# A change to a kernel

A Trainium2 kernel in Tile. Each change is traced through the code before it is run; then its result is given, and at the end why.

## The inputs

From the reference program:

~~~python
D_MODEL = 2048
BATCH = 1
SEQ = 256
DEPTH = 2
GRID_W = 64
CTX_LEN = 256
N_MIXERS = 3
EXPAND = 2
D_BRANCH = EXPAND * D_MODEL
FNET_GROUPS = 16
FNET_GROUP_DIM = D_BRANCH // FNET_GROUPS
ATTN_HEAD_DIM = 64
ATTN_Q_HEADS = D_BRANCH // ATTN_HEAD_DIM
ATTN_KV_HEADS = 8
ATTN_GROUP = ATTN_Q_HEADS // ATTN_KV_HEADS
WINDOW = 128
ATTN_BLOCK = 128
ROPE_BASE = 10000.0
GMLP_CHUNK = 128
GMLP_GROUPS = 16
GMLP_GROUP_DIM = D_BRANCH // GMLP_GROUPS
EPS = 1e-6
NEG_INF = -1e30
kernel_name = 'hybrid_fnet_swa_gmlp_prefix_dit'
_drawn_inputs = setup_inputs
def setup_inputs(seed: int = 0) -> dict:
    key = jax.random.key(seed)
    ks = jax.random.split(key, 18)
    n_of = [len(range(m, DEPTH, N_MIXERS)) for m in range(N_MIXERS)]
    kvw2 = 2 * ATTN_KV_HEADS * ATTN_HEAD_DIM
    def nrm(k, shape, s):
        return jax.random.normal(k, shape, jnp.float32) * s
    return {
        'x': nrm(ks[0], (BATCH, SEQ, D_MODEL), 1.0),
        'c': nrm(ks[1], (BATCH, D_MODEL), 1.0),
        'ctx': nrm(ks[2], (BATCH, CTX_LEN, D_MODEL), 1.0),
        'c_ctx': nrm(ks[3], (D_MODEL,), 1.0),
        'norm_g': 1.0 + nrm(ks[4], (DEPTH, D_MODEL), 0.02),
        'ada_w': nrm(ks[5], (DEPTH, D_MODEL, 3 * D_MODEL), 0.5 * D_MODEL ** -0.5),
        'ada_b': nrm(ks[6], (DEPTH, 3 * D_MODEL), 0.02),
        'w_out': nrm(ks[7], (DEPTH, D_BRANCH, D_MODEL), D_BRANCH ** -0.5),
        'fnet_w_in': nrm(ks[8], (n_of[0], D_MODEL, 2 * D_BRANCH), D_MODEL ** -0.5),
        'fnet_w_mix': nrm(ks[9], (n_of[0], FNET_GROUPS, FNET_GROUP_DIM, FNET_GROUP_DIM), FNET_GROUP_DIM ** -0.5),
        'attn_w_in': nrm(ks[10], (n_of[1], D_MODEL, 2 * D_BRANCH + kvw2), D_MODEL ** -0.5),
        'attn_sink': nrm(ks[11], (n_of[1], ATTN_Q_HEADS), 0.5),
        'gmlp_w_in': nrm(ks[12], (n_of[2], D_MODEL, 3 * D_BRANCH), D_MODEL ** -0.5),
        'gmlp_w_s': nrm(ks[13], (n_of[2], GMLP_GROUPS, GMLP_CHUNK, GMLP_CHUNK), GMLP_CHUNK ** -0.5),
        'gmlp_b_s': 1.0 + nrm(ks[14], (n_of[2], GMLP_GROUPS, GMLP_CHUNK), 0.02),
        'gmlp_ln_g': 1.0 + nrm(ks[15], (n_of[2], D_BRANCH), 0.02),
        'gmlp_ln_b': nrm(ks[16], (n_of[2], D_BRANCH), 0.02),
        'final_g': 1.0 + nrm(ks[17], (D_MODEL,), 0.02),
    }
def setup_inputs(seed=0):
    import zlib
    import numpy as np
    out = dict(_drawn_inputs(seed))
    spreads = {}
    factors = {'ctx': 4.084, 'norm_g': 8.0, 'ada_b': 4.499, 'attn_sink': 8.0, 'final_g': 2.823}
    for name, (base, spread) in spreads.items():
        noise = np.random.default_rng([zlib.crc32(name.encode()), seed]).standard_normal(out[name].shape)
        drawn = base * np.exp(spread * noise) if base else spread * noise
        out[name] = __import__('jax').numpy.asarray(drawn.astype(out[name].dtype))
    for name, factor in factors.items():
        out[name] = (out[name] * factor).astype(out[name].dtype)
    return out
~~~

## The kernel

This version passes the check below. Parts that the changes do not touch are left out, as marked.

~~~python
from contextlib import ExitStack, contextmanager, nullcontext
import numpy as np
import concourse.bass as bass
import concourse.tile as tile
from concourse import bass_isa, mybir
from concourse._compat import with_exitstack
from concourse.masks import make_identity
F32 = mybir.dt.float32
F32R = mybir.dt.float32r
F16 = mybir.dt.float16
BF16 = mybir.dt.bfloat16
AF = mybir.ActivationFunctionType
ALU = mybir.AluOpType
AX = mybir.AxisListType
P = 128
D = 2048
KT = D // P
DB = 4096
NB = DB // P
# ... lines 20 to 26 left out
def tile_dit(ctx: ExitStack, tc: tile.TileContext, a: dict, out: bass.AP):
    nc = tc.nc
    V, S, PE, GP = nc.vector, nc.scalar, nc.tensor, nc.gpsimd
    const = ctx.enter_context(tc.tile_pool(name="const", bufs=1))
    rawp = ctx.enter_context(tc.tile_pool(name="raw", bufs=3))
    wsp = ctx.enter_context(tc.tile_pool(name="ws", bufs=6))
    actp = ctx.enter_context(tc.tile_pool(name="act", bufs=33))
    pp = ctx.enter_context(tc.tile_pool(name="ps", bufs=8, space=bass.MemoryType.PSUM))
    dram = ctx.enter_context(tc.tile_pool(name="dram", bufs=1, space=bass.MemoryType.DRAM))
    def psum():
        return pp.tile([P, 512], F32, tag="ps", name="ps")
    def raw(src, q=None):
        t = rawp.tile([P, D], F32, tag="raw", name="raw")
        n = src.shape[-1]
        last_dma[0] = (q or nc.sync).dma_start(t[:, :n], src).ins
        return t
    last_dma = [None]
    def act(dt=F32, n=512):
        return actp.tile([P, n], dt, tag="act", name="act")
# ... lines 46 to 50 left out
    def split(h, l, src, eng=V):
        last_cast[0] = S.copy(h, src).ins
        last_sub[0] = eng.tensor_tensor(l, src, h.bitcast(F32), op=ALU.subtract).ins
    def half_split(t, i):
        h = wsp.tile([P, 1024], F32R, tag="ws", name="wh")
        l = wsp.tile([P, 1024], F32R, tag="ws", name="wl")
        split(h, l, t[:, i * 1024 : (i + 1) * 1024])
        return h, l
    def ws_split(t):
        return [half_split(t, i) for i in range(2)]
    def mm3(o, wh, wl, xh, xl, start, stop):
        PE.matmul(o, wh, xh, start=start, stop=False)
        PE.matmul(o, wh, xl, start=False, stop=False)
        return PE.matmul(o, wl, xh, start=False, stop=stop).ins
    def rsqrt(pool, src, w, tag, ahead=None, high=None):
# ... lines 66 to 68 left out
        if ahead is None:
            V.tensor_scalar(v, src, 1.0 / D, EPS, op0=ALU.mult, op1=ALU.add)
        else:
            V.tensor_scalar(v, ahead, 1.0 / D, EPS, op0=ALU.mult, op1=ALU.add)
            V.scalar_tensor_tensor(v, src, 1.0 / D, v, op0=ALU.mult, op1=ALU.add).ins
        pow_end[0] = GP.tensor_tensor(r, v, mhalf[:, 0:w], op=ALU.pow).ins
        V.tensor_tensor(t, r, r, op=ALU.mult)
        V.scalar_tensor_tensor(t, t, -0.5, v, op0=ALU.mult, op1=ALU.mult)
        if high is not None:
            V.scalar_tensor_tensor(high, t, 1.5, r, op0=ALU.add, op1=ALU.mult)
        V.scalar_tensor_tensor(r, t, 1.5, r, op0=ALU.add, op1=ALU.mult)
# ... lines 80 to 87 left out
    def bcast_rows(r4, dst):
        o = psum()
# ... lines 90 to 92 left out
    gs0 = const.tile([P, KT, 2], F32, name="gs0")
    sh0 = const.tile([P, KT, 2], F32, name="sh0")
    gt0 = const.tile([P, KT, 2], F32, name="gt0")
    gs1 = const.tile([P, KT, 2], F32, name="gs1")
    sh1 = const.tile([P, KT, 2], F32, name="sh1")
    gt1 = const.tile([P, KT, 1], F32, name="gt1")
    cc = cload("cc", [P, KT, 2], nc.sync)
    adab = cload("adab", [P, 2, 3, KT, 2], nc.scalar)
    ng = cload("ng", [P, 2, KT, 2], nc.scalar)
    S.activation(cc, cc, AF.Silu)
    fold_end = [None]
    def load_uh(g, kh, ld=raw, *until):
        return ld(a["wu"][g, kh], *until)[:, : 8 * 2 * 127].rearrange("p (k s c) -> p k s c", k=8, s=2)
    def fold_uh(v, g, kh):
        m = wsp.tile([P, 8, 127], F32, tag="ws", name="wm")
        fold_end[0] = V.tensor_tensor(m, v[:, :, 0, :], v[:, :, 1, :], op=ALU.subtract).ins
# ... lines 109 to 116 left out
            nc.gpsimd.dma_start(out=v[:, :, 0, :], in_=b, accum_op=ALU.add)
        return v[:, :, 0, :], m
    def split_part(nm, t):
        l = wfp.tile([P, 8, 127], F32R, tag="wf", name=f"w{nm}l")
        h = wfp.tile([P, 8, 127], F32R, tag="wf", name=f"w{nm}h")
        split(h, l, t)
        return h, l
    def split_uh(v, m):
        return {"m": split_part("m", m), "p": split_part("p", v)}
    lay0 = ctx.enter_context(ExitStack())
    adap = lay0.enter_context(tc.tile_pool(name="ada", bufs=1))
    def small(tag, dt=F32, bufs=4):
        return adap.tile([P, 1], dt, tag=tag, name=tag, bufs=bufs)
    def squares(dump, src, col, scale=1.0):
        sq_ins[0] = S.activation(dump, src, AF.Square, scale=scale, accum_out=col).ins
    def total(col):
# ... lines 133 to 140 stand in the diff
            S.activation(d, d, AF.Copy, scale=down)
        return u, d
    sq_ins = [None]
    def split16(h, l, src, up):
        last_cast[0] = S.activation(h, src, AF.Copy, scale=up).ins
        last_sub[0] = V.scalar_tensor_tensor(l, src, up, h, op0=ALU.mult, op1=ALU.subtract).ins
    def half16():
        return wsp.tile([P, D], F16, tag="ws", name="w16")
    r_bc = adap.tile([P, 512], F32, name="r_bc")
    c32 = adap.tile([P, KT, 32], F32, name="c32")
    GP.memset(c32, 0.0)
    V.tensor_copy(c32[:, :, 0:2], cc)
    hx = []
    us = ctx.enter_context(ExitStack())
    sta = ctx.enter_context(ExitStack())
    std = ctx.enter_context(ExitStack())
    sx = sta.enter_context(tc.tile_pool(name="sx", reuse_waits="tile", bufs=1))
    with tc.tile_pool(name="st", reuse_waits="tile", bufs=1, side="right") as st:
        xn = [sx.tile([P, D], F32, name=f"xn{t}") for t in range(4)]
# ... lines 160 to 163 left out
        f0 = st.tile([P, KT, 2], F32, name="f0")
        sh16 = st.tile([P, KT, 2], F32, name="sh16")
        dump = st.tile([P, D], F32, tag="raw2", name="dump", bufs=2)
        sxd = std.enter_context(tc.tile_pool(name="sxd", reuse_waits="tile", bufs=1, side="right"))
# ... lines 168 to 171 left out
        for t in range(4):
# ... lines 173 to 175 left out
            V.tensor_scalar(dh[:, t], dm[:, t % 2], rr[:, t : t + 1], None, op0=ALU.mult)
            V.scalar_tensor_tensor(dl[:, t], dm[:, t % 2], rr[:, t : t + 1], dh[:, t].bitcast(F32), op0=ALU.mult, op1=ALU.subtract)
        ring = [["raw", -1] for _ in range(3)] + [["raw2", -1], ["raw2", 0]] + [["raw3", -1] for _ in range(2)]
        def raw_st(src, until, slots=7, kind=None):
            slot = min([r for r in ring[:slots] if kind in (None, r[0])], key=lambda r: r[1])
            slot[1] = until
            if slot[0] == "raw":
                return raw(src)
            t = (st if slot[0] == "raw2" else sxd).tile([P, D], F32, tag=slot[0], name=slot[0], bufs=2)
            nc.sync.dma_start(t[:, : src.shape[-1]], src)
# ... lines 186 to 188 left out
        def pe_next():
            with tc.issue_after(pe_end[0]) if pe_end[0] else nullcontext():
# ... lines 191 to 194 left out
        def ada_tile(i):
            nb, which, kg = i // 8, 1 - i // 4 % 2, i % 4
            t = raw_st(a["awp"][which, nb, kg], i / 2)
            if kg == 0:
                oa[0] = psum()
            for j in range(4):
                with pe_next():
                    r = PE.matmul(oa[0][j * 32 : (j + 1) * 32, :], c32[:, kg * 4 + j, :], t[:, j * 512 : (j + 1) * 512], start=kg == 0, stop=kg == 3)
            pe_end[0] = r.ins
        def ada_rows():
            rows = st.tile([P, 512], F32, tag="rows", name="rows")
            rows_end[0] = S.copy(rows, oa[0]).ins
            return rows
        def ada_fin(nb, which, rows):
            o2 = psum()
# ... lines 210 to 212 left out
            pe_end[0] = r.ins
            kq = slice(nb * 4, nb * 4 + 4)
            dst = (sh0, gs0)[which][:, kq, :]
            V.tensor_reduce(dst, o2.rearrange("p (a j s) -> p a s j", a=4, j=4)[:, :, 0:2, :], axis=AX.X, op=ALU.add)
            V.tensor_tensor(dst, dst, adab[:, 0, which, kq], op=ALU.add)
            if which:
                V.scalar_tensor_tensor(dst, dst, 1.0, ng[:, 0, kq], op0=ALU.add, op1=ALU.mult)
        def fix_f0(nb):
            kq = slice(nb * 4, nb * 4 + 4)
            V.tensor_scalar(sh16[:, kq], sh0[:, kq], 16.0, None, op0=ALU.mult)
            V.tensor_tensor(f0[:, kq], f0[:, kq], gs0[:, kq], op=ALU.mult)
            V.tensor_tensor(f0[:, kq], f0[:, kq], sh16[:, kq], op=ALU.add)
            for k in range(nb * 4, nb * 4 + 4):
                h, l = hx[k]
                V.tensor_copy(h[:, :, 0], f0[:, k, :])
                f0_end[0] = V.tensor_tensor(l[:, :, 0], f0[:, k, :], h[:, :, 0].bitcast(F32), op=ALU.subtract).ins
        xs, od = {}, {}
        def x_split(nb, ss_=(0, 1)):
            for s in ss_:
                hl = [wsp.tile([P, 1024], F32R, tag="ws", name=n_) for n_ in ("xh", "xl")]
                for t in range(2):
                    h, l = (w[:, t * 512 : (t + 1) * 512] for w in hl)
                    x = xn[s * 2 + t][:, nb * 512 : (nb + 1) * 512]
                    if nb:
                        split(h, l, x)
# ... lines 238 to 241 left out
        def dft_unit(k, ss_=(0, 1)):
            nb, j = k // 4, k % 4
            if k not in od:
                od[k] = psum()
            q = slice(j * P, (j + 1) * P)
# ... lines 247 to 271 left out
        def u_step(g, nm, k):
# ... lines 273 to 281 left out
            wh, wl = wu[g][k // 8][nm]
# ... lines 283 to 291 left out
        for g, nm, k in (
            (0, "m", 0), (0, "p", 0), (0, "m", 4), (1, "m", 0), (0, "p", 4), (1, "p", 0), (1, "m", 4), (0, "s", 0), (1, "p", 4), (0, "s", 4),
            (0, "m", 8), (1, "m", 8), (0, "p", 8), (1, "p", 8), (0, "s", 8), (2, "m", 0), (2, "m", 4), (0, "m", 12), (1, "m", 12),
            (2, "m", 8), (2, "m", 12), (2, "p", 0), (2, "p", 4), (2, "p", 8), (0, "p", 12), (0, "s", 12), (1, "p", 12), (2, "p", 12),
        ):
            fill += [(g, nm, k + i) for i in range(4)]
        def fill_pe(n):
            for _ in range(n):
                g, nm, k = fill.pop(0)
# ... lines 301 to 355 left out
        wfp = us.enter_context(tc.tile_pool(name="wfp", reuse_waits="tile", bufs=8))
# ... lines 357 to 367 left out
        ua = us.enter_context(tc.tile_pool(name="ua", reuse_waits="tile", bufs=2))
# ... lines 369 to 398 left out
        mk = cload("mk", [96, G], nc.scalar, adap)
        wsr = wsp.tile([P, 512], F32, tag="ws", name="wsr")
        nc.scalar.dma_start(wsr, a["wsp"])
        ada_fin(*pend.pop())
        fix_f0(1)
        with tc.issue_after(rows_end[0]), tc.issue_after(f0_end[0]):
# ... lines 405 to 408 left out
        with tc.issue_after(last_sub[0]):
# ... lines 410 to 412 left out
        split(ch, cl, cst)
        spw = wsp.tile([P, 1024], F32R, tag="ws", name="spw")
        sph, spl = spw[:, 0:512], spw[:, 512:1024]
        split(sph, spl, wsr)
# ... lines 417 to 426 left out
        with pe_next(), tc.issue_after(f0_end[0]):
# ... lines 428 to 430 left out
        with tc.issue_after(scale_end[0]):
# ... lines 432 to 436 left out
        with tc.issue_after(scale_act[0]):
# ... lines 438 to 445 left out
        with tc.issue_after(f0_end[0]):
            wu[1][1]["p"] = split_part("p", raws[1, 1][0])
        def split_ws(nm, t):
            l = wsp.tile([P, 8, 127], F32R, tag="ws", name=f"w{nm}l")
            h = wsp.tile([P, 8, 127], F32R, tag="ws", name=f"w{nm}h")
            split(h, l, t)
            return h, l
        def fold_2(kh, nm):
            v = v2[kh]
            if nm == "p":
# ... lines 456 to 458 left out
            fold_end[0] = V.tensor_tensor(m, v[:, :, 0, :], v[:, :, 1, :], op=ALU.subtract).ins
# ... lines 460 to 467 left out
        with tc.issue_after(f0_end[0]):
            m2 = fold_2(0, "m")
        ada_tile(27)
        v2.append(load_uh(2, 1, raw_st, 20, 5, "raw2"))
        rows = ada_rows()
        with tc.issue_after(rows_end[0]):
            wu[2][0]["m"] = split_ws("m", m2)
        fill_pe(2)
        with tc.issue_after(fold_end[0]):
            ada_fin(3, 1, rows)
        for k in range(12, KT):
            with tc.issue_after(last_sub[0]):
# ... lines 480 to 483 left out
        with tc.issue_after(scale_end[0]):
            m2 = fold_2(1, "m")
        with tc.issue_after(fold_end[0]):
            fold_2(0, "p")
        wu[2][1]["m"] = split_ws("m", m2)
        with tc.issue_after(last_sub[0]):
            fold_2(1, "p")
        fill_pe(6)
        ada_tile(30)
        fill_pe(4)
        ada_tile(31)
        rows = ada_rows()
        for kh in range(2):
            wu[2][kh]["p"] = split_part("p", v2[kh][:, :, 0, :])
        fill_pe(4)
        ada_fin(3, 0, rows)
        fix_f0(3)
        fill_pe(len(fill))
    w4 = adap.tile([P, 4], F32, name="w4")
    hsc = adap.tile([P, 2, KT, 2], F32, name="hsc")
    hq = [small("hq") for _ in range(3)]
# ... lines 505 to 511 stand in the diff
    up = us.enter_context(tc.tile_pool(name="up", reuse_waits="tile", bufs=2))
    ft_end = [None] * 3
    evacs = []
    @contextmanager
    def after_evac(g):
        with tc.issue_after(evacs[g][0]), tc.issue_after(evacs[g][1]):
            yield
    asp = up.tile([96, 2, 130], F32R, name="asp", bufs=1)
    for g in range(G):
        if g == 2:
            mix0 = ft_end[0]
        if g == 3:
            with tc.issue_after(f0_end[0]):
                f3 = [fold_uh(load_uh(g, kh), g, kh) for kh in range(2)]
            w = [split_uh(*f3[0]), {"m": split_part("m", f3[1][1])}]
            with tc.issue_after(ft_end[0]), tc.issue_after(ft_end[2]):
                w[1]["p"] = split_part("p", f3[1][0])
            mix1 = ft_end[0]
        elif g == 4:
            w = []
            for kh in range(2):
                with tc.issue_after((mix0, mix1)[kh]):
                    v, m = fold_uh(load_uh(g, kh), g, kh)
                    w.append({"m": split_part("m", m)})
                    if kh == 0:
                        w[0]["p"] = split_part("p", v)
        elif g > 4:
            with tc.issue_after(evacs[g - 2][1]):
                f3 = [fold_uh(load_uh(g, kh), g, kh) for kh in range(2)]
            w = [{"m": split_part("m", f3[0][1])}]
            v = f3[1][0]
        else:
            w = wu[g]
        if g == 0:
            am = []
            for i in range(2):
                mh = up.tile([P, 2, P], F32R, name=f"mh{i}", bufs=1)
                ml = up.tile([P, 2, P], F32R, name=f"ml{i}", bufs=1)
                for z in (mh, ml):
                    S.activation(z[:, :, 0], ident[:, 0:2], AF.Copy, scale=0.0)
                am.append((mh, ml))
        if g == 1:
            pqh, pql, sp = m1
        elif g > 2:
            pqh, pql, sp = load_m(g)
# ... lines 557 to 563 stand in the diff
        if g > 4:
            with tc.issue_after(m_end[2]):
                w.append({"m": split_part("m", f3[1][1])})
                w[0]["p"] = split_part("p", f3[0][0])
        if g > 3:
            with after_evac(g - 1), tc.issue_after(m_end[0]), tc.issue_after(m_end[1]):
                w[1]["p"] = split_part("p", v)
        oa = {} if g > 2 else ou[g]
        def part(xs, ks=range(KT)):
            for nm, c0, c1 in xs:
                if nm not in oa:
                    oa[nm] = psum()[0:127, 0 : 2 * (c1 - c0)].rearrange("p (s j) -> p s j", s=2)
            for k in ks:
                for nm, c0, c1 in xs:
                    wh, wl = w[k // 8][nm]
                    h, l = hx[k]
                    r = mm3(oa[nm], wh[:, k % 8, :], wl[:, k % 8, :], h[:, :, c0:c1], l[:, :, c0:c1], k == 0, k == KT - 1)
            return r
        if g == 2:
            with tc.issue_after(f0_end[0]), tc.issue_after(pe_end[0]):
# ... lines 584 to 586 left out
        elif g == G - 1:
            part(parts, range(2))
            mix()
            part(parts, range(2, KT))
        if g == 0:
            ov = ou[0]["s"]
            S.copy(asp[0:32], ov)
            asp_end = [S.copy(asp[64:96], ov).ins]
            pqh, pql, sp = m0
            asp_end.append(V.tensor_tensor(asp[32:64], ov, asp[0:32].bitcast(F32), op=ALU.subtract).ins)
        mh, ml = am[g % 2]
        split(mh[0:127, :, 1:128], ml[0:127, :, 1:128], oa["m"][:, :, 1:128])
# ... lines 599 to 602 left out
        ph = up.tile([127, 2, 130], F32R, tag="aph", name="aph")
        pl = up.tile([127, 2, 130], F32R, tag="apl", name="apl")
        split(ph, pl, oa["p"])
        evacs.append((last_cast[0], last_sub[0]))
        def mix(g=g, mh=mh, ml=ml, ph=ph, pl=pl, pqh=pqh, pql=pql, sp=sp):
            for db in range(2):
                q = slice(db * P, (db + 1) * P)
                q2 = slice(GD + db * P, GD + (db + 1) * P)
                gs_ = psum()
                gv = gs_[:, 0:256].rearrange("p (s j) -> p s j", s=2)
                mm3(gv, pqh[0:127, q2], pql[0:127, q2], mh[0:127], ml[0:127], True, True)
                gc = psum()
                gcv = gc[:, 0:260].rearrange("p (s j) -> p s j", s=2)
                PE.matmul(gcv, sp[:, q], asp, start=True, stop=False)
                mm3(gcv, pqh[0:127, q], pql[0:127, q], ph, pl, False, True)
                gsb = up.tile([P, 2, P], F32, tag="gsb", name="gsb")
                S.copy(gsb, gv)
                ft = up.tile([P, 2, N], F32, tag="ft", name="ft")
                V.tensor_tensor(ft[:, :, 0:128], gcv[:, :, 0:128], gsb, op=ALU.subtract)
                ft_end[0] = V.tensor_tensor(ft[:, :, 129:256], gcv[:, :, 1:128], gsb[:, :, 1:128], op=ALU.add).ins
                if g == G - 3:
                    ft_end[1] = ft_end[0]
                ft_end[2] = S.copy(ft[:, :, 128:129], gcv[:, :, 128:129]).ins
                (nc.gpsimd if 0 < g < G - 2 else nc.scalar).dma_start(fd[g * 2 + db], ft.rearrange("p s j -> p (s j)"))
# ... lines 627 to 629 left out
    def ada_done(i):
        layer, which, dst = ((0, 2, gt0), (1, 1, gs1), (1, 0, sh1), (1, 2, gt1))[i]
# ... lines 632 to 634 left out
        if (layer, which) == (1, 1):
            V.scalar_tensor_tensor(dst, dst, 1.0, ng[:, 1], op0=ALU.add, op1=ALU.mult)
    def ada_jobs():
        for pieces in ((0,), (1, 2, 3)):
            for kh in range(2):
                cb = adap.tile([P, 2, 1024], F32, tag="cb", name="cb")
                with tc.issue_after(hs_end[2]):
                    nc.gpsimd.dma_start(cb, a["crow"][:, kh].broadcast_to([P, 2, 1024]))
                with tc.issue_after(hs_end[1]):
                    S.activation(cb, cb, AF.Silu)
                for i in pieces:
                    for fg in range(8):
                        w = ada_raw(a["adw"][i, kh, fg])
                        for f in range(2):
                            wf = w[:, f * 1024 : f * 1024 + 1024]
                            for s in range(2 if i < 3 else 1):
                                V.tensor_tensor_reduce(junk, wf, cb[:, s], 1.0, 0.0, ALU.mult, ALU.add, acc[:, i, kh, fg * 2 + f, s : s + 1])
                        if kh == 1 and fg == 7:
                            ada_done(i)
                        yield
        while True:
            yield
    ada = ada_jobs()
# ... lines 658 to 670 stand in the diff
            hl = act(F16, 1024)
            for s in range(2):
                q = slice(s * N, (s + 1) * N)
                t, h, l = xt[:, q], hl[:, q], hl[:, 512 + s * N : 512 + (s + 1) * N]
                with tc.issue_after(ft_end[1]):
                    V.scalar_tensor_tensor(t, t, hsc[:, 0, k, s : s + 1], r_bc[:, q], op0=ALU.mult, op1=ALU.mult)
# ... lines 677 to 800 stand in the diff
        o = psum()
        for j in range(4):
            PE.transpose(o[:, j * P : (j + 1) * P], x1[c * 4 + j][:, tb * P : (tb + 1) * P], ident)
# ... lines 804 to 812 stand in the diff
    r4h = const.tile([P, 4], F32R, name="r4h")
    r4l = const.tile([P, 4], F32R, name="r4l")
    r4 = rsqrt(const, ssum[1], 4, "q", ssum[0], r4h)
    V.tensor_tensor(r4l, r4, r4h.bitcast(F32), op=ALU.subtract)
    r_bc1 = act()
    with tc.issue_after(st_end[0]):
        o = psum()
        PE.transpose(o[0:KT, 0:P], gt1.rearrange("p k s -> p (k s)"), ident)
        gr = const.tile([KT, P], F32, name="gr")
        S.copy(gr, o[0:KT, 0:P])
        with tc.issue_after(pow_end[0]):
            nc.gpsimd.dma_start(gated.rearrange("o (k p) -> (o k) p", p=P), gr)
        for c, tb in ((0, 0), (0, 1), (1, 0), (1, 1), (2, 0)):
            x1_turn(tb, c)
    r_ps = [psum()[:, 0:N] for _ in range(2)]
    for t in range(4):
        for i, rp in enumerate((r4h, r4l)):
            bc_end = PE.matmul(r_ps[t // 2][:, t % 2 * P : (t % 2 + 1) * P], rp[:, t : t + 1].broadcast_to([P, P]), identr, start=i == 0 and t % 2 == 0, stop=i == 1 and t % 2 == 1).ins
    with tc.issue_after(bc_end):
        x1_turn(1, 2)
    lay0.close()
    l1c = ctx.enter_context(tc.tile_pool(name="l1c", reuse_waits="tile", bufs=1))
# ... lines 835 to 838 left out
    V.tensor_scalar(nsink, sink, -1.0, None, op0=ALU.mult)
    V.tensor_scalar(sink, sink, -float(np.log(PS)), None, op0=ALU.add)
    def roped(dst, src, tb, pool, tag="rt", eng=V):
        t2 = pool.tile([P, 512], F32, tag=tag, name="rt")
        sv = src.rearrange("p (h d) -> p h d", d=64)
        eng.tensor_tensor(dst.rearrange("p (h d) -> p h d", d=64), sv, rope[:, 0, tb, :].unsqueeze(1).broadcast_to([P, 8, 64]), op=ALU.mult)
        s4 = src.rearrange("p (h a t i) -> p h a t i", a=2, t=2, i=16)
        t4 = t2.rearrange("p (h a t i) -> p h a t i", a=2, t=2, i=16)
        sn = rope[:, 1, tb, :].rearrange("p (a t i) -> p a t i", a=2, t=2)
        for t in range(2):
            eng.tensor_tensor(t4[:, :, :, t, :], s4[:, :, :, 1 - t, :], sn[:, :, t, :].unsqueeze(1).broadcast_to([P, 8, 2, 16]), op=ALU.mult)
        eng.tensor_tensor(dst, dst, t2, op=ALU.add)
    with tc.tile_pool(name="h1", reuse_waits="tile", bufs=16) as h1p:
# ... lines 852 to 854 left out
        with tc.tile_pool(name="kvp", reuse_waits="tile", bufs=2) as kvp:
            hc1 = []
            oner = kvp.tile([P, P], F32R, name="oner", bufs=1)
            S.activation(oner, ident, AF.Identity, bias=1.0, scale=0.0)
            for k in range(KT):
# ... lines 860 to 862 left out
                for s, h in ((0, hx), (1, hc)):
                    q = slice(s * N, (s + 1) * N)
                    V.scalar_tensor_tensor(t[:, q], x1[k][:, q], gs1[:, k, s : s + 1], r_bc1[:, q] if k else r_ps[s], op0=ALU.mult, op1=ALU.mult)
                    a_ = S.activation(h[:, 0:N], t[:, q], AF.Identity, bias=sh1[:, k, s : s + 1]).ins
                    if s == 0:
                        a_end = a_
                    e = V.scalar_tensor_tensor(h[:, N : 2 * N], t[:, q], sh1[:, k, s : s + 1], h[:, 0:N].bitcast(F32), op0=ALU.add, op1=ALU.subtract).ins
                if k == 0:
                    h_end = [e] + [S.copy(r_bc1[:, i * N : (i + 1) * N], r_ps[i]) for i in range(2)]
                    with tc.issue_after(bc_end), tc.issue_after(a_end):
                        x1_turn(0, 3)
                        x1_turn(1, 3)
                hx1.append(hx)
                hc1.append(hc)
            o = [[psum() for _ in range(2)] for _ in range(4)]
            for kg in range(8):
                with tc.issue_after(h_end[0]), tc.issue_after(sq_end[0]):
                    w = ws_split(raw(a["wkv"][kg])) if kg else [w0, half_split(wr, 1)]
                for j in range(2):
                    k = kg * 2 + j
                    wh, wl = w[j]
                    for tb in range(4):
                        h = (hx1, hc1)[tb // 2][k]
                        c = (tb % 2) * P
                        for kv in range(2):
                            q = slice(kv * 512, (kv + 1) * 512)
                            mm3(o[tb][kv], h[:, c : c + P], h[:, N + c : N + c + P], wh[:, q], wl[:, q], k == 0, k == KT - 1)
            kr = []
            for tb in range(4):
# ... lines 892 to 894 left out
                vs.append((t, ab))
# ... lines 896 to 900 left out
                kr.append(t)
            l1 = psum()
            for tb in range(4):
                PE.matmul(l1, oner, vs[tb][1], start=tb == 0, stop=tb == 3)
            l1s, up_, ex = act(), act(), act(I32)
            V.tensor_scalar(l1s, l1, 2.0**-96, None, op0=ALU.max)
            V.tensor_scalar(ex, l1s.bitcast(I32), 23, None, op0=ALU.logical_shift_right)
            V.tensor_scalar(up_.bitcast(I32), ex, -1.0, 268.0, op0=ALU.mult, op1=ALU.add)
            V.tensor_scalar(up_.bitcast(I32), up_.bitcast(I32), 23, None, op0=ALU.logical_shift_left)
            V.tensor_scalar(ex, ex, -30.0, None, op0=ALU.add)
            dn = [actp.tile([P, 4, 2, 64], F32, tag="act", name="dn") for _ in range(2)]
            for i in range(2):
                V.tensor_scalar(dn[i].bitcast(I32), ex[:, i * N : (i + 1) * N].rearrange("p (h d) -> p h d", d=64).unsqueeze(2).broadcast_to([P, 4, 2, 64]), 23, None, op0=ALU.logical_shift_left)
            for tb in range(4):
                t = vs[tb][0]
                va = actp.tile([P, 8, P], F16, tag="act", name="v")
                tv = t.rearrange("p (h d) -> p h d", d=64)
                V.tensor_tensor(t, t, up_, op=ALU.mult)
                S.copy(va[:, :, 0:64], tv)
                GP.tensor_tensor(va[:, :, 64:128], tv, va[:, :, 0:64], op=ALU.subtract)
                v01.append(va)
# ... lines 922 to 924 left out
        with tc.tile_pool(name="at", reuse_waits="tile", bufs=2) as at:
# ... lines 926 to 933 left out
            def y_split(k):
                if 16 <= k < 24:
                    t = act(F32R)
                else:
                    t = (h1p if k < 16 else fin[0]).tile([P, 512], F32R, tag="h1" if k < 16 else "ys", name="ys", bufs=16)
                split(t[:, 0:N], t[:, N : 2 * N], y1[k // 2][:, (k % 2) * N : (k % 2 + 1) * N], GP if k < 24 else V)
                yh.append(t)
# ... lines 941 to 959 left out
            def prep_kk(hk):
# ... lines 961 to 963 left out
                src = kT[hk // 2][b : b + 64, :]
# ... lines 965 to 1018 left out
            def prep(u):
                kind, n, i, _ = u
                if kind == "o":
                    return w1_next()
                src = (kind, n, i // 2)
# ... lines 1024 to 1026 left out
            ready = {}
            def emit_unit():
# ... lines 1029 to 1044 left out
                wh, wl = w
# ... lines 1046 to 1176 left out
        with tc.tile_pool(name="fin", reuse_waits="tile", bufs=1) as fp:
# ... lines 1178 to 1206 left out
            for kg in range(16):
                w = ws_split(raw(a["wo1b"][kg]))
                for j in range(2):
                    k = kg * 2 + j
                    wh, wl = w[j]
# ... lines 1212 to 1221 left out
            def finish(tb):
                s2, v, t2, r = (fp.tile([P, 1], F32, tag=n_, name=n_, bufs=2) for n_ in ("s2", "fv", "ft", "fr"))
# ... lines 1224 to 1227 left out
                last = ss[:, tb * 4 + n : tb * 4 + n + 1]
# ... lines 1229 to 1233 left out
                wide = rawp.tile([P, D], F32, tag="raw", name="wide")
                for c, c0, c1 in ((2, 0, 256), (0, 0, 512), (2, 256, 512), (3, 0, 512), (1, 0, 512)):
                    t = x2[tb][c][:, c0:c1]
                    q = slice(c * 512 + c0, c * 512 + c1)
                    if c == 3:
                        V.scalar_tensor_tensor(wide[:, q], t, r, fg[:, q], op0=ALU.mult, op1=ALU.mult)
                        q = slice(1280, D)
                        t = wide[:, q]
                    elif c == 2:
                        o_ = wide[:, q] if c0 else t
                        V.tensor_scalar(o_, t, r, None, op0=ALU.mult)
                        if c0:
                            continue
                    else:
                        S.activation(t, t, AF.Copy, scale=r)
                    (nc.scalar if tb and c == 1 else nc.sync).dma_start(out[tb * P : (tb + 1) * P, q], t)
            held = []
            for kg in range(8):
                t = raw(a["wo1c"][kg])
                if kg < 5:
                    w = [(h[:, q], l[:, q]) for h, l in ws_split(t) for q in (slice(0, 512), slice(512, 1024))]
                else:
                    w = []
                    for i in range(2):
                        if kg * 2 + i < 13:
                            for j in range(2):
                                h, l = act(F32R), act(F32R)
                                split(h, l, t[:, (i * 2 + j) * 512 : (i * 2 + j + 1) * 512])
                                w.append((h, l))
                        else:
                            h, l = half_split(t, i)
                            w += [(h[:, q], l[:, q]) for q in (slice(0, 512), slice(512, 1024))]
                for j in range(4):
                    step(kg * 4 + j, 0, *w[j])
                    if kg < 5:
                        step(kg * 4 + j, 1, *w[j])
                    else:
                        held.append((kg * 4 + j, w[j]))
            evac(0, 3, o[0])
            finish(0)
            for k, w in held[:-4]:
                step(k, 1, *w, last=NB - 5)
            evac(1, 3, o[1], square=False)
            for h in range(2):
                q = slice(h * 256, h * 256 + 256)
                o[1] = psum()
                for k, w in held[-4:]:
                    step(k, 1, *w, q, NB - 4)
# ... lines 1282 to 1286 left out
def _tables():
# ... lines 1288 to 1292 left out
    t = {"dmat": dm.reshape(2, P, N).transpose(1, 0, 2)}
# ... lines 1294 to 1307 left out
    cs = np.stack([np.cos(an), np.cos(an)], 2).reshape(N, 64)
    sn = np.stack([-np.sin(an), np.sin(an)], 2).reshape(N, 64)
    t["rope"] = np.stack([cs, sn]).reshape(2, 2, P, 64).transpose(2, 0, 1, 3)
# ... lines 1311 to 1317 left out
def _layout(i):
    ac = np.ascontiguousarray
# ... lines 1320 to 1324 left out
    m["xT"] = ac(xp.T.reshape(KT, P, 512).transpose(1, 0, 2))
    feat = lambda v: v.reshape(v.shape[:-1] + (-1, P))
    m["cc"] = ac(np.stack([i["c"][0].reshape(KT, P), i["c_ctx"].reshape(KT, P)], -1).transpose(1, 0, 2))
    b = i["ada_b"].reshape(2, 3, KT, P).transpose(3, 0, 1, 2)
    m["adab"] = ac(np.stack([b, b], -1))
    g = i["norm_g"].reshape(2, KT, P).transpose(2, 0, 1)
    m["ng"] = ac(np.stack([g, g], -1))
    w = i["ada_w"][0][:, :4096].reshape(4, 4, P, 2, 4, 512)
    m["awp"] = ac(w.transpose(3, 4, 0, 2, 1, 5).reshape(2, 4, 4, P, D))
    wf = i["fnet_w_in"][0]
    u = wf[:, :DB].reshape(2, 8, P, G, GD)
    ab = np.stack([u[..., 1:128], u[..., 255:128:-1]], -2)
    m["wu"] = ac(ab.transpose(3, 0, 2, 1, 4, 5).reshape(G, 2, P, 8 * 2 * 127))
    sp = np.concatenate([wf[:, :DB].reshape(KT, P, G, GD)[..., 0], wf[:, :DB].reshape(KT, P, G, GD)[..., 128]], -1)
    m["wsp"] = ac(sp.transpose(1, 0, 2).reshape(P, KT * 32))
    wm = i["fnet_w_mix"][0]
    wa = np.concatenate([wm[:, 1:128], wm[:, 0:1]], 1)
    wb = np.concatenate([wm[:, 255:128:-1], wm[:, 128:129]], 1)
    m["wm"] = ac(np.stack([wa, wb], 2))
# ... lines 1344 to 1350 stand in the diff
    wa = i["attn_w_in"][0]
    m["wkv"] = ac(wa[:, DB : DB + 1024].reshape(8, 2, P, 1024).transpose(0, 2, 1, 3).reshape(8, P, D))
    m["wq"] = ac(wa[:, :DB].reshape(4, 4, P, 8, 512).transpose(3, 0, 2, 1, 4).reshape(8, 4, P, D))
    m["wz1"] = ac(wa[:, DB + 1024 :].reshape(KT, P, NB, P).transpose(2, 1, 0, 3).reshape(NB, P, D))
    w1 = i["w_out"][1]
    for nm, c0, kn, cn in (("wo1a", 0, 4, 512), ("wo1b", 512, 2, 1024), ("wo1c", 1536, 4, 512)):
        m[nm] = ac(w1[:, c0 : c0 + cn].reshape(NB // kn, kn, P, cn).transpose(0, 2, 1, 3).reshape(NB // kn, P, D))
    m["sink"] = ac(np.broadcast_to(i["attn_sink"][0], (P, 64)))
    m["fg"] = ac(i["final_g"].reshape(1, D))
    return m
_OUT = (N, D)
def kernel(**inputs):
    import concourse.bacc as bacc
    from concourse.bass_utils import run_bass_kernel_spmd
    inputs = {k: np.asarray(v) for k, v in inputs.items()}
    arrays = _layout(inputs)
# ... lines 1367 to 1373 left out
~~~

## The check

Each version is built for the chip and then run in the instruction-level simulator with its race detector on. The run must end, and the outputs must be finite and agree with the reference within bounds. A version can fail by a data race, a semaphore race, a deadlock, NaN or inf, wrong values, a read of memory that it has not written, or a refusal by the build. The simulator fills memory that was never written with NaN and refuses most reads of bytes that still belong to an earlier tile. Tile gives a tile its slot at its first write; tiles of one tag take their slots in the order in which the code first writes them, while other ready work may be reordered; a deadlock over slots is found when the kernel is built.

## Change 1, to the kernel above

~~~diff
--- before.py
+++ after.py
@@ -133,8 +133,8 @@
         tot = small("tot")
         GP.partition_all_reduce(tot, col, P, bass_isa.ReduceOp.add)
         return tot
-    def scale(tot, down=None, bufs=6):
-        u, d = small("up", bufs=bufs), small("dn", bufs=bufs)
+    def scale(tot, down=None, tag="", bufs=6):
+        u, d = small("up" + tag, bufs=bufs), small("dn" + tag, bufs=bufs)
         V.tensor_scalar(u.bitcast(I32), tot.bitcast(I32), -0.5, float(204 << 23), op0=ALU.mult, op1=ALU.add)
         V.reciprocal(d, u)
         if down is not None:
@@ -505,7 +505,7 @@
     squares(hsc[:, 0], gs0, hq[0], 64.0)
     squares(hsc[:, 1], sh0, hq[1], 1.5)
     V.tensor_tensor(hq[2], hq[0], hq[1], op=ALU.add)
-    hup, hdn = scale(total(hq[2]))
+    hup, hdn = scale(total(hq[2]), None, "h", 1)
     V.tensor_scalar(hsc[:, 0], gs0, hup, None, op0=ALU.mult)
     V.tensor_scalar(hsc[:, 1], sh0, hup, None, op0=ALU.mult)
     fd = [dram.tile([P, 512], F32, name=f"fd{b}") for b in range(NB)]
@@ -557,7 +557,7 @@
         if g == 13:
             w1 = small("w1", bufs=1)
             V.tensor_reduce(w1, w4, axis=AX.X, op=ALU.add)
-            u4, d4 = scale(total(w1), hdn)
+            u4, d4 = scale(total(w1), hdn, "4", 1)
         if 8 <= g < 12:
             t = raw(a["wz0"][g - 8])
             squares(t, t, w4[:, g - 8 : g - 7])
@@ -658,13 +658,20 @@
     adat = lay0.enter_context(tc.tile_pool(name="adat", bufs=1))
     junk = adat.tile([P, 1024], BF16, name="junk")
     acc = adat.tile([P, 4, 2, KT, 2], F32, name="acc")
-    with tc.tile_pool(name="yp", reuse_waits="tile", bufs=32) as ypool:
-        ys = []
-        for b in range(NB):
-            y = ypool.tile([P, 512], F32, tag="y", name="y")
-            ys.append(y)
+    YA = 8
+    with tc.tile_pool(name="yp", reuse_waits="tile", bufs=33 - YA) as ypool, tc.tile_pool(name="zp", reuse_waits="tile", bufs=3) as zp:
+        ys = [act() if b < YA else ypool.tile([P, 512], F32, tag="y", name="y") for b in range(NB)]
         hs = []
         hs_end = [None] * 3
+        turn = [0]
+        def raw6(src):
+            turn[0] += 1
+            if turn[0] % 2:
+                return raw(src)
+            t = zp.tile([P, D], F32, tag="rawz", name="rawz")
+            last_dma[0] = nc.sync.dma_start(t, src).ins
+            return t
+        ada_raw = raw6
         def make_hs(k):
             xt = act()
             hs_end[2] = nc.gpsimd.dma_start(xt, a["xT"][:, k, :]).ins
@@ -677,124 +684,131 @@
                 hs_end[1] = S.activation(h, t, AF.Identity, bias=hsc[:, 1, k, s : s + 1]).ins
                 hs_end[0] = V.scalar_tensor_tensor(l, t, hsc[:, 1, k, s : s + 1], h, op0=ALU.add, op1=ALU.subtract).ins
             hs.append((hl[:, 0:512], hl[:, 512:1024]))
-        with tc.tile_pool(name="zp", reuse_waits="tile", bufs=1) as zp:
-            turn = [0]
-            def raw4(src):
-                turn[0] += 1
-                if turn[0] % 4:
-                    return raw(src)
-                t = zp.tile([P, D], F32, tag="rawz", name="rawz")
-                last_dma[0] = nc.sync.dma_start(t, src).ins
-                return t
-            ada_raw = raw4
-            def z_out(b, o, dn):
-                y = ys[b]
-                z = act()
-                S.activation(z, o, AF.Silu, scale=dn)
-                V.tensor_tensor(y, y, z, op=ALU.mult)
-                if b >= 4:
-                    with tc.issue_after(hs_end[0]) if b < 8 else nullcontext():
-                        for _ in range(2 if b in (10, 17, 24) else 1):
-                            next(ada)
-            def fetch(b):
-                t, h, q = raw4(a["wz"][b - 4]), half16(), small("wq")
-                squares(h, t, q)
-                return t, h, *scale(total(q), hdn)
-            o4 = [psum() for _ in range(4)]
-            for kg in range(4):
-                wr = raw4(a["wz0"][kg])
-                wh, wl = half16(), half16()
-                for i in range(2):
-                    make_hs(kg * 4 + i * 2)
-                    q = slice(i * 1024, (i + 1) * 1024)
-                    with tc.issue_after(hs_end[0]) if kg else nullcontext(), tc.issue_after(hs_end[1]) if kg else nullcontext():
-                        split16(wh[:, q], wl[:, q], wr[:, q], u4)
-                    make_hs(kg * 4 + i * 2 + 1)
-                for j in range(4):
-                    k = kg * 4 + j
-                    for b in range(4):
-                        q = slice(j * 512 + b * P, j * 512 + (b + 1) * P)
-                        mm3(o4[b], wh[:, q], wl[:, q], hs[k][0], hs[k][1], k == 0, k == KT - 1)
-            for b in range(4):
-                with tc.issue_after(last_dma[0]):
-                    nc.sync.dma_start(ys[b], fd[b])
-            for b in range(4):
-                z_out(b, o4[b], d4)
-            nxt = {4: fetch(4), 5: fetch(5)}
-            for b in range(4, NB):
-                t, wh, wu_, wd = nxt.pop(b)
-                wl = half16()
-                split16(wh, wl, t, wu_)
-                if b + 2 < NB:
-                    nxt[b + 2] = fetch(b + 2)
-                with tc.issue_after(last_dma[0]):
-                    nc.sync.dma_start(ys[b], fd[b])
-                o = psum()
-                for k in range(KT):
-                    q = slice(k * P, (k + 1) * P)
-                    mm3(o, wh[:, q], wl[:, q], hs[k][0], hs[k][1], k == 0, k == KT - 1)
-                z_out(b, o, wd)
-        ada_raw = raw
-        x1, sqs = [], []
-        yy = {}
-        def y_split0(i):
-            for j in range(2):
-                h, l = act(F32R), act(F32R)
-                split(h, l, ys[i % 16 * 2 + j])
-                yy[i, j] = (h, l)
-        def evac0(k, o):
-            t = xin.pop(0)
-            t2 = act()
+        yq = adap.tile([P, NB], F32, name="yq")
+        yup, ydn, yy = [None] * 2, [None] * 2, []
+        def z_out(b, o, dn):
+            y = ys[b]
+            z = act()
+            S.activation(z, o, AF.Silu, scale=dn)
+            V.tensor_tensor(y, y, z, op=ALU.mult)
+            squares(z, y, yq[:, b : b + 1])
+        def y_scale(i):
+            q = small("yt", bufs=2)
+            V.tensor_reduce(q, yq[:, i * 16 : i * 16 + 16], axis=AX.X, op=ALU.add)
+            yup[i], ydn[i] = scale(total(q), None, "y", 2)
+        def y_split():
+            b = len(yy)
+            t = act(F16, 1024) if b < YA else ypool.tile([P, 1024], F16, tag="y", name="y16")
+            split16(t[:, 0:512], t[:, 512:1024], ys[b], yup[b // 16])
+            yy.append((t[:, 0:512], t[:, 512:1024]))
+        def ada_step(n):
+            for _ in range(n):
+                next(ada)
+        outs = [(b, 0) for b in range(4)] + [(b, 1) for b in range(4)] + [(b, i) for b in range(4, KT) for i in range(2)]
+        jobs = [("wz", b - 4, b) for b in range(4, NB)] + [("wo0", (b, i), i) for b, i in outs]
+        ready = {}
+        def fetch(n):
+            if n >= len(jobs):
+                return
+            nm, at_, i = jobs[n]
+            t, h, q = raw6(a[nm][at_]), half16(), small("wq")
+            squares(h, t, q)
+            ready[n] = t, h, *scale(total(q), hdn if nm == "wz" else ydn[i])
+        def weights(n):
+            t, wh, up_, dn = ready.pop(n)
+            wl = half16()
+            split16(wh, wl, t, up_)
+            fetch(n + 2)
+            return wh, wl, dn
+        o4 = [psum() for _ in range(4)]
+        for kg in range(4):
+            wr = raw6(a["wz0"][kg])
+            wh, wl = half16(), half16()
+            for i in range(2):
+                make_hs(kg * 4 + i * 2)
+                q = slice(i * 1024, (i + 1) * 1024)
+                with tc.issue_after(hs_end[0]) if kg else nullcontext(), tc.issue_after(hs_end[1]) if kg else nullcontext():
+                    split16(wh[:, q], wl[:, q], wr[:, q], u4)
+                make_hs(kg * 4 + i * 2 + 1)
+            for j in range(4):
+                k = kg * 4 + j
+                for b in range(4):
+                    q = slice(j * 512 + b * P, j * 512 + (b + 1) * P)
+                    mm3(o4[b], wh[:, q], wl[:, q], hs[k][0], hs[k][1], k == 0, k == KT - 1)
+        for b in range(4):
+            with tc.issue_after(last_dma[0]):
+                nc.sync.dma_start(ys[b], fd[b])
+        for b in range(4):
+            z_out(b, o4[b], d4)
+        fetch(0)
+        fetch(1)
+        for b in range(4, NB):
+            wh, wl, dn = weights(b - 4)
+            with tc.issue_after(last_dma[0]):
+                nc.sync.dma_start(ys[b], fd[b])
+            o = psum()
+            for k in range(KT):
+                q = slice(k * P, (k + 1) * P)
+                mm3(o, wh[:, q], wl[:, q], hs[k][0], hs[k][1], k == 0, k == KT - 1)
+            z_out(b, o, dn)
+            if b == 15:
+                y_scale(0)
+            if b >= 16:
+                y_split()
+            with tc.issue_after(hs_end[0]) if b < 8 else nullcontext():
+                ada_step(1)
+        x1, sqs, xin = [], [], {}
+        sq_end, st_end, sums = [None], [None], []
+        def evac0(b, i, o, dn):
+            t = xin[b]
+            gd = adap.tile([P, 2], F32, tag="gd", name="gd", bufs=4)
+            V.tensor_scalar(gd, gt0[:, b, :], dn, None, op0=ALU.mult)
+            t2 = act() if i else None
             for s in range(2):
                 q = slice(s * N, (s + 1) * N)
-                V.scalar_tensor_tensor(t[:, q], o[:, q], gt0[:, k, s : s + 1], t[:, q], op0=ALU.mult, op1=ALU.add)
-                if k >= 14:
+                V.scalar_tensor_tensor(t[:, q], o[:, q], gd[:, s : s + 1], t[:, q], op0=ALU.mult, op1=ALU.add)
+                if i and b >= 14:
                     sq_end[0] = S.activation(t2[:, q], t[:, q], AF.Square).ins
+            if i == 0:
+                return
             x1.append(t)
-            if k < 14:
+            if b < 14:
                 S.activation(t2, t, AF.Square)
-            if 0 < k < 13:
+            if 0 < b < 13:
                 V.tensor_tensor(sqs[0], sqs[0], t2, op=ALU.add)
             else:
                 sqs.append(t2)
         def row_sums(i):
             for t in range(4):
                 st_end[0] = PE.matmul(sums[i // 2][:, (i % 2 * 4 + t) * 64 : (i % 2 * 4 + t + 1) * 64], sqs[i][:, t * P : (t + 1) * P], ones.broadcast_to([P, 64]), start=True, stop=True).ins
-        xin, sq_end, st_end, sums = [], [None], [None], []
         identr = act(F32R)[:, 0:P]
         S.copy(identr, ident)
-        ada_rate = {2: 2, 4: 2, 6: 2, 14: 0, 15: 0, 16: 0, 25: 2, 26: 2, 27: 2, 28: 2, 29: 0, 30: 0, 31: 0}
-        y_split0(0)
-        for i in range(32):
-            sw, kg = i // 16, i % 16
-            if kg == 0:
-                o = [psum() for _ in range(8)]
-            w = ws_split(raw(a["wo0"][sw, kg]))
-            if i < 31:
-                y_split0(i + 1)
-            else:
+        for n, (b, i) in enumerate(outs):
+            if n == 0:
+                y_scale(1)
+            wh, wl, dn = weights(n + NB - 4)
+            if n < 4:
+                for _ in range(4):
+                    y_split()
+            if i == 0:
+                t = act()
+                nc.gpsimd.dma_start(t, a["xT"][:, b, :])
+                xin[b] = t
+            if n == 31:
                 wr = raw(a["wkv"][0])
                 w0 = half_split(wr, 0)
-            if kg >= 12:
-                for k in range(sw * 8 + (kg - 12) * 2, sw * 8 + (kg - 12) * 2 + 2):
-                    t = act()
-                    nc.gpsimd.dma_start(t, a["xT"][:, k, :])
-                    xin.append(t)
-            for _ in range(ada_rate.get(i, 1)):
-                next(ada)
-            edge = kg in (0, 15)
-            for j, b in [(j, b) for b in range(8) for j in range(2)] if edge else [(j, b) for j in range(2) for b in range(8)]:
-                q = slice(b * P, (b + 1) * P)
-                last = i == 31 and (j, b) == (1, 7)
-                if last:
-                    sums.append(psum())
+            ada_step(0 if n > 29 else 2 if n > 19 else 1)
+            o = psum()
+            for k in range(16):
+                q = slice(k * P, (k + 1) * P)
+                if n == 31 and k == 15:
+                    sums += [psum(), psum()]
                     with tc.issue_after(e):
-                        row_sums(0)
-                        row_sums(1)
-                with tc.issue_after(st_end[0]) if last else nullcontext():
-                    e = mm3(o[b], w[j][0][:, q], w[j][1][:, q], *yy[i, j], kg + j == 0, kg * 2 + j == NB - 1)
-                if kg == 15 and j == 1:
-                    evac0(sw * 8 + b, o[b])
+                        for j in range(3):
+                            row_sums(j)
+                with tc.issue_after(st_end[0]) if st_end[0] else nullcontext():
+                    e = mm3(o, wh[:, q], wl[:, q], *yy[i * 16 + k], k == 0, k == 15)
+            evac0(b, i, o, dn)
     x1d = dram.tile([2, P, D], F32, name="x1d")
     gated = dram.tile([1, D], F32, name="gated")
     def x1_turn(tb, c):
@@ -804,9 +818,7 @@
         t = act()
         S.copy(t, o)
         nc.sync.dma_start(x1d[tb, :, c * 512 : (c + 1) * 512], t)
-    sums.append(psum())
-    for i in (2, 3):
-        row_sums(i)
+    row_sums(3)
     ssum = [const.tile([P, 4], F32, name=f"ssum{i}") for i in range(2)]
     for d, b in zip(ssum, sums):
         V.tensor_reduce(d, b.rearrange("p (i t c) -> p t i c", i=2, t=4)[:, :, :, 0], axis=AX.X, op=ALU.add)
@@ -1344,7 +1356,7 @@
     m["wz0"] = ac(wf[:, DB : DB + 512].reshape(4, 4, P, 512).transpose(0, 2, 1, 3).reshape(4, P, D))
     m["wz"] = ac(wf[:, DB + 512 :].reshape(KT, P, NB - 4, P).transpose(2, 1, 0, 3).reshape(NB - 4, P, D))
     wo = i["w_out"][0]
-    m["wo0"] = ac(wo.reshape(16, 2, P, 2, 1024).transpose(3, 0, 2, 1, 4).reshape(2, 16, P, D))
+    m["wo0"] = ac(wo.reshape(2, 16, P, KT, P).transpose(3, 0, 2, 1, 4).reshape(KT, 2, P, D))
     ad = [i["ada_w"][0][:, 2 * D :]] + [i["ada_w"][1][:, j * D : (j + 1) * D] for j in (1, 0, 2)]
     m["adw"] = ac(np.stack(ad).reshape(4, 2, 1024, 8, 2, P).transpose(0, 1, 3, 5, 4, 2).reshape(4, 2, 8, P, D))
     m["crow"] = ac(np.stack([i["c"][0], i["c_ctx"]]).reshape(2, 2, 1024).transpose(1, 0, 2)[None])
~~~

### Trace

1. The hunks, in order.
- `scale` gains `tag`: tags "up"+tag and "dn"+tag.
- `hup, hdn` move to "uph"/"dnh", one slot each; `u4, d4` to "up4"/"dn4".
- Pools: `yp` goes from 32 to 25 slots of 2 KiB, `zp` from 1 to 3 of 8 KiB. `ys[0..7]` move to tag "act". `raw6` replaces `raw4`.
- Main hunk: `yq`, `y_scale`, fp16 `y_split`, one job list for `wz` and `wo0`, and one PSUM bank per (b, i) unit instead of eight. `evac0` runs in two passes, and `row_sums` moves.
- `sums.append` and the loop over (2, 3) become `row_sums(3)`.
- `_layout`: new order for `wo0`.

2. `scale` callers. `scale(total(q), hdn if nm == "wz" else ydn[i])` keeps the default tag with 6 slots. The per-block values live for about three jobs (n, n+1, n+2). `hup`/`hdn`, `u4`/`d4` and the two "upy"/"dny" pairs have slots of their own, so they hold none of the 6. No slot cycle.

3. Layout. `wo.reshape(2, 16, P, KT, P)` has axes (i, k, p, b, c); `transpose(3, 0, 2, 1, 4)` gives (b, i, p, k, c), and the last two make 2048. `a["wo0"][(b, i)]` is therefore [128, 2048], with columns k*128..k*128+127 holding output block b for branch block i*16+k. The matmul pairs that with `yy[i * 16 + k]`. Correct for k = 0, 7, 15.

4. Job indices. There are 28 `wz` jobs (0..27) and 32 `wo0` jobs (28..59). The z loop calls `weights(b - 4)`, 0..27; the output loop calls `weights(n + NB - 4)`, 28..59. Each fetches two ahead; 60 and 61 return at once. Is `ydn[0]` set when job 28 is fetched? That is in `weights(26)`, b = 30, and `y_scale(0)` ran at b = 15. Job 32, the first with i = 1, is fetched in `weights(30)` at n = 2; `y_scale(1)` ran at n = 0. Both are defined. `y_split` for blocks 0..15 runs at b = 16..31, after `yup[0]`; blocks 16..31 are split at n = 0..3, four each, after `yup[1]`. The first i = 1 unit is n = 4, so `yy[16..31]` exist.

5. Does every `yq` column have a writer before its reduction? `squares(z, y, yq[:, b : b + 1])` runs in each `z_out`. Columns 0..15 are written by b = 15 and 16..31 by b = 31. Yes.

6. Tag "y", 25 slots. `ys[8..31]` need 24. At b = 24 the live tiles are ys 8..24 (17) plus one y16, after which ys[8] is free. At b = 31 the 24 ys less those split (8..14), plus y16 8..14, make 24; y16 of 15 makes 25, then ys[15] is released. At n = 0..3 each y16 again takes the 25th slot and frees one. Is each freed tile read later? `split16` is its last reader. No cycle.

7. Tag "act", 33 slots. z phase: 16 `hl` plus 8 ys is 24, plus `xt` and `z`; a y16 of blocks 0..7 briefly makes one more. At n = 0: 16 `hl` until their last matmul, 8 y16, `identr`, four x tiles: 29. At the end: 8 y16, 16 x1, `identr`, 4 in `sqs`: 29. It fits with room for transients.

8. Tag "ws", 6 slots. Before job n: h and l of n-1, h of n and h of n+1, four. `wl` of n is the fifth and h of n+2 the sixth; h and l of n-1 then free after its matmuls. At n = 31 no fetch follows: two of job 58, two of 59 and two of `w0` are six. No cycle.

9. Tags "raw" and "rawz", 3 slots each. With one fetch and one `ada_step(1)` per trip, all fetches fall on one pool. Tile n is last read by `split16` before `fetch(n + 2)`, so at most two tiles are held there. With two ada steps per trip the fetches alternate pools. No block.

10. Ada steps. The generator needs 16 + 48 = 64 steps; an earlier pool exit must not strand any. The z loop gives 28, n = 0..19 give 20, n = 20..29 give 20: 68. `ada_done(0)` is step 16, in the z loop, so `gt0` is written before the first `gd`. The spare steps only yield, and none touches `zp` after it closes.

11. PSUM and row sums. Each unit uses one group, k = 0 start, k = 15 stop, in its own bank. At n = 31, k = 15, `sqs` holds b = 0, 13, 14: three entries, and `row_sums` 0, 1, 2 are called. `sums` has two banks; row 2 uses columns 0..255 of `sums[1]`. `row_sums(3)` comes after `evac0(15, 1)` appended the fourth and uses 256..511. Does its `start=True` damage row 2? The Trainium skill's PSUM page says `first_mm` clears bits, not data, and each 64-column product is a single matmul. It does not. `e` is set from the previous trips before `issue_after(e)`.

12. `evac0`. For i = 0 it adds o*gd into the x tile and returns; for i = 1 it adds the second half and appends. Outs order gives i = 1 in b = 0..15 order, so `x1` is ordered. The VectorE add has one PSUM input, `o`, the other in SBUF, as the PSUM page demands. `gd` is gt0 times `dn`, and `dn` is 1/(u_w u_y): `scale` multiplies the reciprocal by `ydn[i]`. The sides use different y scales, but each has its own `gd`.

13. fp16 range. u is about 2^(204-190.5) = 2^13.5 over the root of the sum, so no scaled element passes about 12,300, below the fp16 limit. For y, about 2^20 elements give a scaled rms near 11; the low half carries the residual to about 2^-25 absolute. The product of two such splits is near fp32 quality. The dump of squared weights in fp16 stays small. Values hold.

14. Space. raw 24,576 + ws 24,576 + act 67,584 + yp 51,200 + zp 24,576 = 192,512. `r_bc`, `c32`, `cb` add 12,288; `junk` and `acc` 3,072: 207,872. Small ada tiles at 32-byte padding: w4, hsc, mk, tot, up, dn, hq, wq, w1 are 1,152; the new ones (yq 128, gd 4, yt 2, eight up/dn) 576. Total 209,600 of about 212,800. Printed constants (gs0..gt1, cc, adab, ng, about 1,856), the identity 512 and later `gr`, r4h, r4l, ssum and rsqrt tiles about 740 come to about 3,110, leaving about 100 bytes. Several constants stand in omitted lines, so the sum closes narrowly but is not proved.

15. Names after the block: `w0` and `wr` are set at n = 31 by `raw` and `half_split`, outside `zp`; `identr`, `sums`, `sq_end`, `st_end` and `x1` remain. `ready` is rebound only later, after the last `weights`.

16. Weighing. No fault in indices, slots, order or scale was found. The riskiest new access is the y16 write into "y" with one spare slot, closed by `split16` being the last read of `ys[b]`. The remaining doubt is the tight space sum. The forecast is a pass.

Verdict before the run: it passes the check (chance of passing: 77 in 100).

### Result

The version passed the check.

## Why change 1 passed

A near version deadlocked:

~~~text
DeadlockException: Deadlock detected!
Tile y16_6174 (needed by I-6175, InstActivation from kernel.py::145) is waiting for a slot of tag 'y' of pool 'yp' (bufs=25); all of that tag's slots are held by y16_5545, y16_5623, y16_5701, y16_5779, y16_5859, y16_5940, y16_6018, y16_6096, y_4121, y_4122, y_4123, y_4124, y_4125, y_4126, y_4127, y_4128, y_4129, y_4130, y_4131, y_4132, y_4133, y_4134, y_4135, y_4136, y_4137.
Tile raw_7006 (needed by I-7007, InstDMACopy from kernel.py::41) is waiting for a slot of tag 'raw' (without tag= or offset=, a tile's tag is its name) of pool 'raw' (bufs=3); all of that tag's slots are held by raw_6742, raw_6830, raw_6918.
[cut]
~~~

From that version to this one:

~~~diff
--- before.py
+++ after.py
@@ -134,6 +134,6 @@
         GP.partition_all_reduce(tot, col, P, bass_isa.ReduceOp.add)
         return tot
-    def scale(tot, down=None, bufs=6):
-        u, d = small("up", bufs=bufs), small("dn", bufs=bufs)
+    def scale(tot, down=None, tag="", bufs=6):
+        u, d = small("up" + tag, bufs=bufs), small("dn" + tag, bufs=bufs)
         V.tensor_scalar(u.bitcast(I32), tot.bitcast(I32), -0.5, float(204 << 23), op0=ALU.mult, op1=ALU.add)
         V.reciprocal(d, u)
@@ -506,5 +506,5 @@
     squares(hsc[:, 1], sh0, hq[1], 1.5)
     V.tensor_tensor(hq[2], hq[0], hq[1], op=ALU.add)
-    hup, hdn = scale(total(hq[2]))
+    hup, hdn = scale(total(hq[2]), None, "h", 1)
     V.tensor_scalar(hsc[:, 0], gs0, hup, None, op0=ALU.mult)
     V.tensor_scalar(hsc[:, 1], sh0, hup, None, op0=ALU.mult)
@@ -558,5 +558,5 @@
             w1 = small("w1", bufs=1)
             V.tensor_reduce(w1, w4, axis=AX.X, op=ALU.add)
-            u4, d4 = scale(total(w1), hdn)
+            u4, d4 = scale(total(w1), hdn, "4", 1)
         if 8 <= g < 12:
             t = raw(a["wz0"][g - 8])
@@ -696,8 +696,8 @@
             q = small("yt", bufs=2)
             V.tensor_reduce(q, yq[:, i * 16 : i * 16 + 16], axis=AX.X, op=ALU.add)
-            yup[i], ydn[i] = scale(total(q))
+            yup[i], ydn[i] = scale(total(q), None, "y", 2)
         def y_split():
             b = len(yy)
-            t = act(F16, 1024) if 16 <= b < 16 + YA else ypool.tile([P, 1024], F16, tag="y", name="y16")
+            t = act(F16, 1024) if b < YA else ypool.tile([P, 1024], F16, tag="y", name="y16")
             split16(t[:, 0:512], t[:, 512:1024], ys[b], yup[b // 16])
             yy.append((t[:, 0:512], t[:, 512:1024]))
~~~

The place most easily broken is the slot count of tag 'y' (25) while y16 copies are made beside live ys tiles. `act(F16, 1024) if b < YA` keeps it right. `ys[0..7]` came from `act()`, so splitting them frees "act" slots and nothing in yp; their y16 copies go to "act" too.

At b = 24, yp then holds ys 8..24 (17), and y16 of block 8 is the eighteenth. Later each yp y16 releases one ys, with a peak of 25.

The near version wrote `if 16 <= b < 16 + YA`. Blocks 0..7 then put eight y16 tiles in yp at b = 16..23 and freed no yp slot. With ys 8..24 that is 8 + 17 = 25, exactly the eight y16 and seventeen y names in the message. The waiting y16_6174 is the ninth, block 8; only its own split releases ys[8]. The blocked instruction is an activation, as the first line of `split16` is. The wait on 'raw' is likely downstream.

The rule, which the message bears out: a slot returns only after the last access to its tile. The `scale` tag changes are not needed to explain the visible part of the message. The deadlock was found while building, so no program reached a chip.

The trace in hindsight. The forecast was right. Step 6 decided it: its counts recompute as 17 + 1 = 18 at b = 24 and 17 + 7 + 1 = 25 at b = 31. Step 7 places blocks 0..7 in "act", the placement that the near version lacked.

Step 13 is false in "the low half carries the residual to about 2^-25 absolute". Near 11 the fp16 spacing is 2^-7, so the residual reaches 2^-8, and its own rounding error reaches 2^-20; 2^-25 is only the rounding error among the subnormals, half of their 2^-24 step. Relative to 11 that is about 2^-23.5, so its conclusion stands. Its bound of about 12,300 is also slightly low: the bit formula makes u times the root of the sum as much as 1.54 times 2^13, about 12,600, which is still far below the fp16 limit.

Step 14's sums recompute (209,600 of about 212,800), but it rested on left-out constants; the pass settles that space sufficed and that no slot cycle arose in "y", "act" or "ws".

To carry over. When a pool shrinks and replacement tiles are written beside the originals, check for each replacement that the tile whose release it enables is in the same pool, and count slots at the trip where originals and replacements overlap most.
